# A change to a kernel

A Trainium2 kernel in raw Bass. Each change is traced through the code before it is run; then its result is given, and at the end why.

## The inputs

From the reference program:

~~~python
D_MODEL = 1024
BATCH = 1
SEQ = 256
DEPTH = 1
N_META = 16
DN_HEADS = 4
DN_HEAD_DIM = 128
DN_WIDTH = DN_HEADS * DN_HEAD_DIM
DN_CONV = 4
DN_CHUNK = 64
SB_HEADS = 8
SB_HEAD_DIM = 64
SB_WIDTH = SB_HEADS * SB_HEAD_DIM
SB_BLOCK = 128
N_BRANCH = 2
IN_COLS = 4 * DN_WIDTH + 2 * DN_HEADS + 3 * SB_WIDTH + N_BRANCH * D_MODEL
SPLIT_POINTS = [3 * DN_WIDTH, 4 * DN_WIDTH, 4 * DN_WIDTH + DN_HEADS, 4 * DN_WIDTH + 2 * DN_HEADS,
                4 * DN_WIDTH + 2 * DN_HEADS + 3 * SB_WIDTH]
COL_DN_V0 = 2 * DN_WIDTH
COL_SB_V0 = 4 * DN_WIDTH + 2 * DN_HEADS + 2 * SB_WIDTH
N_GROUPS = 4
EXPERTS_PER_GROUP = 8
TOP_K_IN_GROUP = 2
EXPERT_FF = 256
DEEPNORM_ALPHA = (2.0 * DEPTH) ** 0.25
DEEPNORM_BETA = (8.0 * DEPTH) ** -0.25
LN_EPS = 1e-5
RMS_EPS = 1e-6
DEPTH_2 = 2
N_MIXERS = 3
N_HEADS = 8
HEAD_DIM = D_MODEL // N_HEADS
ROT_DIM = HEAD_DIM // 4
ROPE_THETA = 500000.0
MOBA_BLOCK = 256
MOBA_TOPK = 3
Q_CHUNK = 16
POOL_WINDOWS = (2, 4, 8, 16)
CONV_WIDTH = 3
def setup_inputs(seed=0):
    out = dict(first_inputs(seed))
    for name, value in second_inputs(seed + 1).items():
        if name != "x":
            out[name + "_2"] = value
    return out
def setup_inputs(seed=0):
    import zlib
    import numpy as np
    out = dict(_drawn_inputs(seed))
    spreads = {}
    factors = {'b_gate': 8.0,
     'dn_norm_g': 7.009,
     'router_group_b': 8.0,
     'router_expert_b': 8.0,
     'norm_mix_2': 4.647,
     'norm_final_2': 22.976,
     'norm_mlp_2': 7.479,
     'pool_scale_2': 8.0}
    for name, (base, spread) in spreads.items():
        noise = np.random.default_rng([zlib.crc32(name.encode()), seed]).standard_normal(out[name].shape)
        drawn = base * np.exp(spread * noise) if base else spread * noise
        out[name] = __import__('jax').numpy.asarray(drawn.astype(out[name].dtype))
    for name, factor in factors.items():
        out[name] = (out[name] * factor).astype(out[name].dtype)
    return out
~~~

## The kernel

This version passes the check below. Parts that the changes do not touch are left out, as marked.

~~~python
import math
import numpy as np
import concourse.bass as bass
from concourse import mybir
F32 = mybir.dt.float32
F32R = mybir.dt.float32r
I32 = mybir.dt.int32
ALU = mybir.AluOpType
ACT = mybir.ActivationFunctionType
AX = mybir.AxisListType
P = 128
D = 1024
KD = D // P
SEQ = 256
NT = SEQ // P
META = 16
L = META + SEQ
DN_H = 4
DN_W = DN_H * 128
# ... lines 20 to 24 left out
COL_SB = COL_BA + 2 * DN_H
# ... lines 26 to 43 left out
NM = NT * DN_H + 1
# ... lines 45 to 53 left out
SMALL = {"hmask": DN_H, "idx4": NG, "desc4": NG, "desc8": NE, "freq": HALF, "eps5": 1, "eps6": 1, "one": 1, "zero": 1}
# ... lines 55 to 60 left out
def shape_constants():
# ... lines 62 to 64 left out
    same = (r // 32 == q // 32) & (r % 32 < META) & (q % 32 < META)
    put = {
# ... lines 67 to 69 left out
        "rep": (q % 32 == r) & (r < META),
        "hmask": (r // 32 == np.arange(DN_H)[None, :]) & (r % 32 < META),
# ... lines 72 to 89 left out
def build(nc, t):
    lay, const_w = const_layout()
    mm, tr = nc.tensor.matmul, nc.tensor.transpose
    act = nc.scalar.activation
    tt, ts, stt = nc.vector.tensor_tensor, nc.vector.tensor_scalar, nc.vector.scalar_tensor_tensor
# ... lines 95 to 98 left out
    def parts(name, of, col, cols):
        return nc.alloc_sbuf_tensor_at(name, [P, cols], F32R, offset=placed[of] + 4 * col)[:, :]
# ... lines 101 to 103 left out
    def S(name):
        if name not in named:
            named[name] = nc.alloc_semaphore(name)
        return named[name]
# ... lines 108 to 110 left out
        def __call__(self, ins):
            self.n += 1
            ins.then_inc(self.sem, 1)
            self.eng.wait_ge(self.sem, self.n)
    B = [nc.alloc_psum_tensor(f"bank{i}", [P, 512], F32)[:, :] for i in range(8)]
    ring = sb("ring", [P, SLOTS, UNIT])
    cst = sb("cst", [P, const_w])
    params = sb("params", [P, 4, D])
    X0 = sb("X0", [P, NT, D])
    X1 = sb("X1", [P, 2 * NT, D])
    xmeta = sb("xmeta", [META, D])
    xT = sb("xT", [P, KD, L])
    stats = sb("stats", [P, 3, 2, 6])
    mv = sb("mv", [P, 3, 2])
    small = sb("small", [P, 512])
    arena = sb("arena", [P, 19456])
    taken = {"arena": 0, "small": 0}
    def reg(cols):
        a = taken["arena"]
        taken["arena"] += cols
        assert taken["arena"] <= 19456, taken
        return arena[:, a:a + cols]
    def sm(cols):
        a = taken["small"]
        taken["small"] += cols
        assert taken["small"] <= 512
        return small[:, a:a + cols]
    def C(name, rows=P, cols=None):
        a, w = lay[name]
        return cst[0:rows, a:a + (cols or w)]
    def cube(ap, c):
        return ap.rearrange("p (c i) -> p c i", c=c)
    HALF_U = UNIT // 2
    wlo = cube(parts("w_lo", "ring", 0, SLOTS * UNIT), SLOTS)
    conv_out = cube(reg(12 * L), 12)
    sbT = cube(reg(8 * L), 8)
    sbv = cube(reg(3 * 512), 3)
    zs = cube(reg(NT * 512), NT)
    phase = taken["arena"]
    raw = cube(reg(12 * (L + 3)), 12)
    sq = cube(reg(8 * L), 8)
    taken["arena"] = phase
    AT, XI, XIT, TM, LM, LB, kdec, vb = [cube(reg(NM * P), NM) for _ in range(8)]
    QKT = cube(reg(8 * P), 8)
    kTm, vTm = reg(P), reg(P)
    gB, bB = AT, XI
    vnew, state = AT[:, 0:4, :], XI[:, 0:4, :]
    rhs, odec = TM[:, 0:4, :], (TM[:, 4:8, :], LB[:, 0:4, :])
    junk = LB[:, 4:8, :]
    used_up = conv_out.rearrange("p c t -> p (c t)")
    odT, osT, osb = [cube(used_up[:, a:a + 1024], 4) for a in (8 * L, 4 * L, 0)]
    osb = cube(used_up[:, 0:1024], NT)
    taken["arena"] = phase
    Z = reg(5120)
    SP = reg(5120)
    Z0, Z1, ZM = cube(Z[:, 0:2048], 8), cube(Z[:, 2048:3072], 8), cube(Z[0:META, 3072:5120], 8)
    SP0, SP1, SPM = cube(SP[:, 0:2048], 8), cube(SP[:, 2048:3072], 8), cube(SP[0:META, 3072:5120], 8)
    wr, rbias = cube(arena[:, 18496:18496 + KD * 36], KD), arena[:, 18784:18820]
    hiX = parts("h1_hi", "X1", NT * D, NT * D).rearrange("p (i k c) -> p i k c", i=NT, k=KD)
    loX = parts("h1_lo", "xT", 0, NT * D).rearrange("p (i k c) -> p i k c", i=NT, k=KD)
    taken["arena"] = 0
    sel = cube(parts("select", "arena", 0, NT * PAIR), NT)
    reg(NT * PAIR)
    sel_spill = cube(parts("select_spill", "arena", taken["arena"], NT * SPILL), NT)
    reg(NT * SPILL)
    selw = cube(reg(NT * PAIR), NT)
    selw_spill = cube(reg(NT * SPILL), NT)
    xs = cube(reg(KD * PAIR), KD)
    xs_spill = cube(reg(KD * SPILL), KD)
    ysb = X1[:, 0, :]
    hTs, sg, hid = X1[:, 1, 0:512], X1[:, 1, 512:512 + FF], X1[:, 1, 768:768 + FF]
    lg = cube(reg(2 * 36), 2)
    gl, exl = lg[:, :, 0:NG], lg[:, :, NG:36].rearrange("p t (g e) -> p t g e", g=NG)
    two = lambda: reg(2)
    mx, gs, gp, top1, top2, w1, w2, spill_rank, spill_w = [two() for _ in range(9)]
    gd, oh, g4 = [cube(reg(2 * NG), 2) for _ in range(3)]
    sl, sl2, oh1, oh2, e8, cmb, both = [cube(reg(2 * NE), 2) for _ in range(7)]
    picked, member, weight = [reg(2 * 32).rearrange("p (t g e) -> p t g e", t=2, g=NG) for _ in range(3)]
    outside, rank, tmp = [cube(reg(2 * 32), 2) for _ in range(3)]
    counts, over, pick = reg(32), reg(32), reg(32)
    n_over, c_max, flag_, lift, ovf = reg(1), reg(1), reg(1), reg(1), reg(2)
    assert taken["arena"] <= SPARE, taken
    ovi = sb("ovi", [P, 2], I32)
    taken["arena"] = 0
    qk = cube(reg(NT * 2 * D), NT)
    vv = cube(reg(NT * D), NT)
    qkT = cube(reg(16 * SEQ), 16)
    sc_ = cube(reg(AT_H * 3 * P), AT_H)
    pT = cube(reg(AT_H * 3 * P), AT_H)
    rope_t = [pT[:, 4:8, 0:256].rearrange("p (a h) d -> p a (h d)", a=4)[:, a, 0:256].rearrange("p (h d) -> p h d", h=16) for a in range(4)]
    bands = reg(12 * P).rearrange("p (g b t) -> p g b t", g=4, b=3)
    causal = reg(3 * P)
    taken["arena"] = 18852
    cosine, sine, ang, turn = [cube(reg(2 * HALF), 2) for _ in range(4)]
# ... lines 205 to 213 left out
    xTH = cube(parts("xT_hi", "xT", 0, KD * L), KD)
    gates = X1[:, :, :].rearrange("p (t b) d -> p t b d", t=NT)
# ... lines 216 to 224 left out
    alog, dtb = sm(DN_H), sm(DN_H)
# ... lines 226 to 231 left out
    ssq, rsd = sm(8), sm(8)
# ... lines 233 to 244 left out
    for i, (col, count) in enumerate([(0, 4), (512, 8), (1024, 12), (COL_SB, 16), (COL_SB + 512, 20), (COL_SB + 1024, 23),
                                      (COL_Z, 25)] + [(COL_G + 512 * i, 27 + 2 * i) for i in range(4)]):
        unit(wide(w_in, col), "proj", count)
# ... lines 248 to 316 left out
    def slab(u, k, n=512):
        return slot(u)[:, k * n:(k + 1) * n]
    def landed(eng, u):
        eng.wait_ge(S(f"landed{u % SLOTS}"), 32 * (u // SLOTS + 1))
    N_DN = 12
    N_FM = 20
    GATE0 = 25
    SSQ_BANK = (B[2], B[3], B[6], B[7])
    xblk = lambda i: (META + i * P, P)
# ... lines 326 to 333 left out
    def _(sp):
        def load(u, wait=True):
            if u >= SLOTS and wait:
                sp.wait_ge(S(freed[u - SLOTS][0]), freed[u - SLOTS][1])
            for a, k, src in units[u]:
                n = src.shape[2]
                sp.dma_start(slot(u)[:, a:a + k * n].rearrange("p (k n) -> p k n", k=k), src).then_inc(S(f"landed{u % SLOTS}"), 16)
# ... lines 341 to 382 left out
    def _(pool):
# ... lines 384 to 386 left out
        landed(pool, 0)
# ... lines 388 to 391 left out
        landed(pool, 3)
        for v, name in ((slot_g, "ln1_g"), (slot_b, "ln1_b")):
            pool.dma_start(v, t[name][0].rearrange("(p k) -> p k", k=KD)).then_inc(S("router_in"), 16)
        bcast(params[:, 0, :], t["ln_emb_g"], "params01_in")
        bcast(params[:, 1, :], t["ln_emb_b"], "params01_in")
        bcast(params[:, 2:4, :], t["b_gate"][0], "params23_in")
# ... lines 398 to 410 left out
        for h in range(DN_H):
            nc.gpsimd.tensor_copy(kTm[:, 32 * h:32 * h + META], conv_out[:, 4 + h, 0:META])
            last = nc.gpsimd.tensor_copy(vTm[:, 32 * h:32 * h + META], conv_out[:, 8 + h, 0:META])
# ... lines 414 to 426 left out
        bcast(params[:, 0, :], t["ln1_g"][0], "params01_in")
        bcast(params[:, 1, :], t["ln1_b"][0], "params01_in")
        pool.wait_ge(S("gate_out"), 8)
        bcast(params[:, 2, :], t["ln2_g"][0], "params23_in")
        bcast(params[:, 3, :], t["ln2_b"][0], "params23_in")
# ... lines 432 to 434 left out
        bcast(params[:, 0, :], t["pool_scale_2"][0], "params01_in")
        bcast(params[:, 1, :], t["norm_final_2"], "params01_in")
# ... lines 437 to 442 left out
    def _(pe):
# ... lines 444 to 464 left out
        for k in range(KD):
            if k >= 4:
                pe.wait_ge(S("xT_act" if k % 2 == 0 else "xT_dve"), k // 2 - 1)
            for src, r, col in [(xmeta[:, :], META, 0), (X0[:, 0, :], P, META), (X0[:, 1, :], P, META + P)]:
                last = tr(B[4 + k % 4][:, col:col + r], src[:, k * P:(k + 1) * P], ident[0:r, 0:r])
            last.then_inc(S("xT_psum"), 1)
        group = [0]
        def bank_free(n):
            if 4 <= n < GATE0 + 4:
                pe.wait_ge(S("proj_out"), n - 3)
            elif n >= GATE0 + 4:
                pe.wait_ge(S("gate_out"), n - 3 - GATE0)
        def features(u):
            landed(pe, u)
            for c in range(4):
                n = group[0]
                bank_free(n)
                for k in range(KD):
                    last = mm(B[n % 4][:, 0:L], slab(u, k)[:, c * P:(c + 1) * P], xT[:, k, :], start=(k == 0), stop=(k == KD - 1))
                last.then_inc(S("proj"), 1)
                group[0] += 1
        def tokens(u, tiles):
            landed(pe, u)
            for a, r in tiles:
                n = group[0]
                bank_free(n)
                for k in range(KD):
                    last = mm(B[n % 4][0:r, :], xT[:, k, a:a + r], slab(u, k), start=(k == 0), stop=(k == KD - 1))
                last.then_inc(S("proj"), 1)
                group[0] += 1
        landed(pe, 0)
        for k in range(KD):
            pe.wait_ge(S("xT_act" if k % 2 == 0 else "xT_dve"), k // 2 + 1)
            for c in range(4):
                last = mm(B[c][:, 0:L], slab(0, k)[:, c * P:(c + 1) * P], xT[:, k, :], start=(k == 0), stop=(k == KD - 1))
                if k == KD - 1:
                    last.then_inc(S("proj"), 1)
        group[0] = 4
# ... lines 503 to 506 left out
        for i, (a, r) in enumerate([xblk(0), xblk(1), (0, META)]):
            for k in range(KD):
                last = mm(B[4][0:r, 8 * i:8 * i + 8], xT[:, k, a:a + r], wba[:, k, :], start=(k == 0), stop=(k == KD - 1))
        last.then_inc(S("ba_psum"), 1)
        pe.wait_ge(S("ba_out"), 2)
        mm(B[4][:, 32:40], C("rep", META), ba[0:META, 2, :], start=True, stop=True).then_inc(S("ba_psum"), 1)
        for u in (3, 4):
            features(u)
        tokens(5, [xblk(0), xblk(1)])
# ... lines 516 to 522 left out
        tokens(5, [(0, META)])
        pe.wait_ge(S("ssq_ln"), 8)
        tokens(6, [xblk(0)])
# ... lines 526 to 545 left out
        tokens(6, [xblk(1)])
        pe.wait_ge(S("normed"), 8)
        pe.wait_ge(S("proj_out"), 25)
        for i in range(NT):
            for h in range(DN_H):
                a = META + i * P
                last = tr(B[i][:, h * P:(h + 1) * P], conv_out[:, 4 + h, a:a + P], ident)
            last.then_inc(S("chunk_psum"), 1)
        for i in range(NT):
            for h in range(DN_H):
                a = META + i * P
                last = tr(B[2 + i][:, h * P:(h + 1) * P], conv_out[:, 8 + h, a:a + P], ident)
            last.then_inc(S("chunk_psum"), 1)
        pe.wait_ge(S("meta_stack"), 1)
        tr(B[5][:, 0:P], kTm, ident)
        tr(B[5][:, P:2 * P], vTm, ident).then_inc(S("chunk_psum"), 1)
        pe.wait_ge(S("lb_made"), 3)
        for i in range(NT):
            for h in range(DN_H):
                k_ = conv_out[:, 4 + h, META + i * P:META + (i + 1) * P]
                last = mm((B[4], B[6])[i][:, h * P:(h + 1) * P], k_, k_, start=True, stop=True)
            last.then_inc(S("chunk_psum"), 1)
        mm(B[7][:, 0:P], kTm, kTm, start=True, stop=True).then_inc(S("chunk_psum"), 1)
        for i in range(NT):
            pe.wait_ge(S("chunk_dve"), i + 1)
            for h in range(DN_H):
                a = META + i * P
                last = mm(B[i][:, h * P:(h + 1) * P], conv_out[:, 4 + h, a:a + P], conv_out[:, h, a:a + P], start=True, stop=True)
            last.then_inc(S("chunk_psum"), 1)
        pe.wait_ge(S("chunk_dve"), 8)
        pe.wait_ge(S("chunk_act"), 3)
        pe.wait_ge(S("inverse_start"), 1)
        for lv in range(LEVELS):
            for i, part in enumerate(PARTS):
                if lv:
                    pe.wait_ge(S("inv_step"), 3 * (lv - 1) + i + 1)
                for j, c in enumerate(range(part.start, part.stop)):
                    ax = B[i if i < 2 else 6][:, j * P:(j + 1) * P]
                    last = mm(ax, AT[:, c, :], XI[:, c, :], start=True, stop=True) if lv else tr(ax, AT[:, c, :], ident)
                last.then_inc(S("inv_ax"), 1)
            for i, part in enumerate(PARTS):
                pe.wait_ge(S("inv_masked"), 3 * lv + i + 1)
                if 0 < lv < LEVELS - 1:
                    for j, c in enumerate(range(part.start, part.stop)):
                        mm((B[2], B[3], B[6][:, P:2 * P])[i][:, j * P:(j + 1) * P], XIT[:, c, :], TM[:, c, :], start=True, stop=True)
                for j, c in enumerate(range(part.start, part.stop)):
                    xax = (B[4], B[5], B[6][:, 2 * P:3 * P])[i][:, j * P:(j + 1) * P]
# ... lines 593 to 603 stand in the diff
            for h in range(DN_H):
                last = mm(B[0][:, h * P:(h + 1) * P], conv_out[:, 4 + h, a:a + P], state[:, h, :], start=True, stop=True)
            last.then_inc(S("step_psum"), 1)
            for h in range(DN_H):
                last = mm(B[5][:, h * P:(h + 1) * P], conv_out[:, h, a:a + P], state[:, h, :], start=True, stop=True)
            last.then_inc(S("step_psum"), 1)
            pe.wait_ge(S("rhs_made"), i + 1)
# ... lines 611 to 616 stand in the diff
                    last = mm(B[2][:, h * P:(h + 1) * P], kdec[:, 4 * i + h, :], vnew[:, h, :], start=True, stop=True)
                last.then_inc(S("step_psum"), 1)
            if i:
                pe.wait_ge(S("o_made"), i)
            for h in range(DN_H):
                last = mm(B[7][:, h * P:(h + 1) * P], QKT[:, 4 * i + h, :], vnew[:, h, :], start=True, stop=True)
            last.then_inc(S("step_psum"), 1)
# ... lines 624 to 629 stand in the diff
        pe.wait_ge(S("o_made"), 2)
        for g in range(4):
            for j in range(2):
                h = 2 * (2 * (g % 2) + j) + g // 2
                q_, k_ = head_qk(h)
                last = mm(B[g][:, j * SEQ:(j + 1) * SEQ], k_[:, META:META + P], q_, start=True, stop=True)
            last.then_inc(S("z_psum"), 1)
        for g in range(2):
            for j in range(4):
                q_, k_ = head_qk(2 * j + g)
# ... lines 640 to 650 stand in the diff
                last = mm(bk[0:META, j * SEQ:(j + 1) * SEQ], k_[:, 0:META], q_, start=True, stop=True)
            last.then_inc(S("z_psum"), 1)
# ... lines 653 to 659 stand in the diff
                last = tr(B[6 + i][:, k * P:(k + 1) * P], zs[:, i, k * P:(k + 1) * P], ident)
            last.then_inc(S("mix_psum"), 1)
        pe.wait_ge(S("z_out"), 6)
        pe.wait_ge(S("gate_out"), 8)
        pe.wait_ge(S("sp_made"), 1)
        pe.wait_ge(S("masked"), 2)
        for g in range(4):
            hs = slice(2 * g, 2 * g + 2)
            pair = cube(B[g], 2)
            mm(B[g], C("lower"), SP0[:, hs, :], start=True, stop=False)
            mm(pair[:, :, P:SEQ], C("ones"), SP1[:, hs, :], start=False, stop=True).then_inc(S("later_psum"), 1)
        for g in range(2):
            mm(B[4 + g], C("lower"), SP1[:, 4 * g:4 * g + 4, :], start=True, stop=True).then_inc(S("later_psum"), 1)
        for g in range(4):
            bk = B[(6, 7, 4, 5)[g]]
            if g == 0:
                pe.wait_ge(S("branch_in"), 2)
            if g >= 2:
                pe.wait_ge(S("later_out"), g + 3)
            hs = slice(2 * g, 2 * g + 2)
            mm(bk[0:META, :], C("lower", META, META), SPM[:, hs, :], start=True, stop=False)
            mm(bk[0:META, :], C("ones", P, META), SP0[:, hs, :], start=False, stop=False)
            mm(cube(bk[0:META, :], 2)[:, :, P:SEQ], C("ones", P, META), SP1[:, hs, :], start=False, stop=True).then_inc(S("later_psum"), 1)
        def branch(u, src, n, ready):
            landed(pe, u)
            pe.wait_ge(S("branch_in"), ready)
            for i in range(NT):
                for half in range(2):
                    if n < 4:
                        pe.wait_ge(S("later_out"), n + 1)
                    else:
                        pe.wait_ge(S("branch_out"), n - 3)
                    for k in range(4):
                        last = mm(B[n % 4], src[:, k, i * P:(i + 1) * P], slab(u, k, D)[:, half * 512:(half + 1) * 512], start=(k == 0), stop=(k == 3))
                    last.then_inc(S("branch"), 1)
                    n += 1
        branch(11, odT, 0, 2)
        pe.wait_ge(S("masked"), 4)
        pe.wait_ge(S("w_made"), 3)
        for k in range(4):
            for part in range(3):
                for r in range(2):
                    h, hh = 2 * k + r, 4 * r + k
# ... lines 703 to 708 left out
                    else:
                        last = mm(o, sbv[0:META, 2, vcol], ZM[:, hh, :], start=False, stop=(k % 2 == 1))
# ... lines 711 to 713 left out
        turn(gates[:, :, 0, :], "merged", 0, "four_psum")
        pe.wait_ge(S("branch_out"), 8)
        n = 0
        for half in range(2):
            landed(pe, 13 + half)
            for i in range(NT):
                for k in range(KD):
                    if n == 0 and k % 2 == 0:
                        turned(0, k // 2)
                    last = mm(B[n], xT[:, k, i * P:(i + 1) * P], slab(13 + half, k), start=(k == 0), stop=(k == KD - 1))
# ... lines 724 to 862 left out
        def attention():
# ... lines 864 to 924 left out
            for n in range(4):
                i, half = n // 2, n % 2
                u = U_TWO + 6 + half
                if i == 0:
                    landed(pe, u)
                for k in range(KD):
                    if n == 0 and k % 2 == 0:
                        turned(2, k // 2)
                    last = mm(B[n], xT[:, k, i * P:(i + 1) * P], slab(u, k), start=(k == 0), stop=(k == KD - 1))
# ... lines 934 to 994 left out
        for n in range(4):
            i = n // 2
            for g in (2 * (n % 2), 2 * (n % 2) + 1):
                turned(3, g)
                for k in range(2):
                    last = mm(B[n][:, (g % 2) * FF:(g % 2 + 1) * FF], xT[:, 2 * g + k, i * P:(i + 1) * P], slab(U_POOL, 2 * g + k, FF), start=(k == 0), stop=(k == 1))
# ... lines 1001 to 1003 left out
    def _(sc):
        line = Line(sc, "act_line")
        def four_copies(call):
            for b in (0, 2):
                sc.wait_ge(S("four_psum"), 4 * call + b + 1)
                act(xT[:, 2 * b:2 * b + 2, 0:SEQ], cube(B[4 + b], 2), ACT.Copy).then_inc(S("turned_act"), 1)
        def root(n, cols, out, scale, eps):
            line(act(lnv[:, 0:n], cols, ACT.Ln, scale=scale, bias=eps))
# ... lines 1012 to 1020 left out
        def deviation(n, cols):
            sc.wait_ge(S("var"), n)
            act(lnv[:, cols], mv[:, cols, 1], ACT.Sqrt, bias=C("eps5")).then_inc(S("std"), 1)
# ... lines 1024 to 1026 left out
        for k in range(0, KD, 2):
            sc.wait_ge(S("xT_psum"), k + 1)
            act(xT[:, k, :], B[4 + k % 4][:, 0:L], ACT.Identity, scale=by_feature["emb_g"][:, k:k + 1], bias=by_feature["emb_b"][:, k:k + 1]).then_inc(S("xT_act"), 1)
        sc.wait_ge(S("raw_pad"), 1)
        for c in range(N_DN):
            sc.wait_ge(S("proj"), c + 1)
            act(raw[:, c, 3:3 + L], B[c % 4][:, 0:L], ACT.Copy).then_inc(S("proj_out"), 1)
# ... lines 1034 to 1040 left out
        act(be, ba[:, :, 0:DN_H], ACT.Exp, scale=-1.0).then_inc(S("be_exp"), 1)
        sc.wait_ge(S("ga_abs"), 1)
        line(act(gt, gt, ACT.Exp, scale=-1.0))
        act(gt, gt, ACT.Ln, bias=C("one")).then_inc(S("ga_ln"), 1)
        sc.wait_ge(S("dn_small_in"), 48)
        act(alog, alog, ACT.Exp).then_inc(S("ga_ln"), 1)
        for c in range(8):
            sc.wait_ge(S("proj"), N_DN + c + 1)
            act(sbT[:, c, :], B[(N_DN + c) % 4][:, 0:L], ACT.Copy, scale=(SB_D ** -0.5 if c < 4 else 1.0)).then_inc(S("proj_out"), 1)
        for c in range(8):
            sc.wait_ge(S("ssq_psum"), c + 1)
            act(sq[:, c, :], SSQ_BANK[c % 4][:, 0:L], ACT.Ln, bias=C("eps6")).then_inc(S("ssq_ln"), 1)
        for c in range(8):
            sc.wait_ge(S("ssq_ln"), c + 1)
            act(sq[:, c, :], sq[:, c, :], ACT.Exp, scale=-0.5).then_inc(S("rnorm"), 1)
        sc.wait_ge(S("dec_out"), 1)
        act(ED, DEC, ACT.Exp)
        act(KF, KF, ACT.Exp)
        act(CD, DL, ACT.Exp).then_inc(S("dec_exp"), 1)
        for i, part in enumerate(PARTS):
            sc.wait_ge(S("decay_rows"), i + 1)
            act(LM[:, part, :], LM[:, part, :], ACT.Exp).then_inc(S("lm_exp"), 1)
        for n, (dst, r, f) in enumerate([(sbv[:, 0, :], P, ACT.Copy), (sbv[:, 1, :], P, ACT.Copy), (sbv[0:META, 2, :], META, ACT.Copy),
                                         (zs[:, 0, :], P, ACT.Silu), (zs[:, 1, :], P, ACT.Silu)]):
            sc.wait_ge(S("proj"), N_FM + n + 1)
            act(dst, B[(N_FM + n) % 4][0:r, :], f).then_inc(S("proj_out"), 1)
        for i in range(NT):
            sc.wait_ge(S("chunk_psum"), i + 3)
            for h in range(DN_H):
                c = 4 * i + h
                last = act(vb[:, c, :], B[2 + i][:, h * P:(h + 1) * P], ACT.Copy, scale=BE[:, c:c + 1])
            last.then_inc(S("chunk_act"), 1)
        sc.wait_ge(S("chunk_dve"), 3)
        act(vb[:, 8, :], B[5][:, P:2 * P], ACT.Copy, scale=BE[:, 8:9]).then_inc(S("chunk_act"), 1)
        sc.wait_ge(S("step_psum"), 1)
        act(vnew[:, 0, :], B[0][:, 0:P], ACT.Copy).then_inc(S("v_out"), 1)
        sc.wait_ge(S("step_psum"), 2)
        for h in range(DN_H):
            last = act(state[:, h, :], B[1 + h][:, 0:P], ACT.Copy)
        last.then_inc(S("state_first"), 1)
        for i in range(NT):
            sc.wait_ge(S("step_psum"), 5 * i + 4)
            for h in range(DN_H):
                c = 4 * i + h
                last = act(odec[i][:, h, :], B[5][:, h * P:(h + 1) * P], ACT.Copy, scale=ED[:, c:c + 1])
# ... lines 1086 to 1099 stand in the diff
        for f, kw in ((ACT.Abs, {}), (ACT.Exp, {"scale": -1.0}), (ACT.Ln, {"bias": None})):
            src, srm = (Z[:, 0:3072], Z[0:META, 3072:5120]) if f is ACT.Abs else (SP[:, 0:3072], SP[0:META, 3072:5120])
            kb = {"bias": C("one")} if "bias" in kw else kw
            km = {"bias": C("one", META)} if "bias" in kw else kw
            line(act(SP[:, 0:3072], src, f, **kb))
            if f is ACT.Ln:
                act(SP[0:META, 3072:5120], srm, f, **km).then_inc(S("sp_ln"), 1)
            else:
                line(act(SP[0:META, 3072:5120], srm, f, **km))
        for n in range(8):
            u, i = n // 2, n % 2
            g_ = gates[:, i, u // 2, (u % 2) * 512:(u % 2 + 1) * 512]
            sc.wait_ge(S("gate_out"), n + 1)
            act(g_, g_, ACT.Sigmoid).then_inc(S("gate_sig"), 1)
        for i in range(NT):
            sc.wait_ge(S("mix_psum"), i + 1)
            act(odT[:, :, i * P:(i + 1) * P], cube(B[6 + i], 4), ACT.Copy).then_inc(S("branch_in"), 1)
        sc.wait_ge(S("later_out"), 4)
        act(Z[:, 0:2048], Z[:, 0:2048], ACT.Exp).then_inc(S("w_made"), 1)
        sc.wait_ge(S("later_out"), 6)
        act(Z[:, 2048:3072], Z[:, 2048:3072], ACT.Exp).then_inc(S("w_made"), 1)
        sc.wait_ge(S("later_out"), 10)
        act(Z[0:META, 3072:5120], Z[0:META, 3072:5120], ACT.Exp).then_inc(S("w_made"), 1)
        for i in range(NT):
            sc.wait_ge(S("mix_psum"), i + 3)
            act(osT[:, 2 * i:2 * i + 2, :], cube(B[6 + i], 2), ACT.Copy).then_inc(S("branch_in"), 1)
        four_copies(0)
        warm_sqrt()
        deviation(5, slice(1, 3))
        def rounded(i):
            sc.wait_ge(S("xhat"), i + 1)
            act(hiX[:, i], X0[:, i, :].rearrange("q (p k) -> q k p", k=KD), ACT.Copy).then_inc(S("h1_round"), 1)
        rounded(0)
        for b in (0, 2):
            sc.wait_ge(S("four_psum"), 4 + b + 1)
            for k in (2 * b, 2 * b + 1):
                last = act(xs[:, k, :], B[4 + b][:, (k % 2) * SEQ:(k % 2 + 1) * SEQ], ACT.Identity, scale=by_feature["ln1_g"][:, k:k + 1], bias=by_feature["ln1_b"][:, k:k + 1])
            last.then_inc(S("turned_act"), 1)
        rounded(1)
        sc.wait_ge(S("router_dve"), 1)
        act(gd, gd, ACT.Exp).then_inc(S("router_act"), 1)
        sc.wait_ge(S("router_dve"), 3)
        act(w2, w2, ACT.Exp).then_inc(S("router_act"), 1)
        def gathered(s_, n, dst, bk, k0):
            sc.wait_ge(S("xs_psum"), total(s_, 18, 16, n + 1))
            for j in range(dst.shape[1]):
                k, w = k0 + j, dst.shape[2]
                last = act(dst[:, j, :], bk[:, j * w:(j + 1) * w], ACT.Identity, scale=slot_g[:, k:k + 1], bias=slot_b[:, k:k + 1])
# ... lines 1148 to 1151 left out
        def quad(s_, q):
# ... lines 1153 to 1161 left out
            act(hTs, B[4], ACT.Copy).then_inc(S("hT_out"), 1)
            sc.wait_ge(S("moe_unit"), down_count(s_, q))
            act(ysb[:, 0:512], B[6], ACT.Copy).then_inc(S("y_act"), 1)
# ... lines 1165 to 1178 left out
        def hi_halves(u, n):
            for i in range(2):
                half = slice(i * HALF_U, (i + 1) * HALF_U)
                act(whi[:, n % 2, half], slot(u)[:, half], ACT.Copy).then_inc(S("split_hi"), 1)
        def qkv_hi(u):
            landed(sc, U_TWO + u)
# ... lines 1185 to 1187 left out
        def turned_hi(call, scale, shift=None):
            for k in range(KD):
# ... lines 1190 to 1192 left out
                if shift is None:
                    last = act(xTH[:, k, 0:SEQ], src, ACT.Copy, scale=scale[:, k:k + 1])
# ... lines 1195 to 1212 left out
        for n in range(12):
# ... lines 1214 to 1216 left out
            act(dst, B[n % 4], ACT.Copy, scale=inv2[:, i:i + 1]).then_inc(S("qkv_out"), 1)
            if i == 1 and u < 4:
                qkv_hi(u + 2)
        for g in range(0, 8, 2):
            sc.wait_ge(S("att_psum"), g + 1)
            act(flat(qkT[:, 2 * g:2 * g + 2, :]), B[4 + g % 4], ACT.Copy).then_inc(S("qkT_act"), 1)
# ... lines 1223 to 1228 left out
        def split_hi(m, q, jj=0, first=None):
            u = mlp_base[m] + q
            sc.wait_ge(S(f"landed{u % SLOTS}"), jj * 32 + 32 * (u // SLOTS + 1))
# ... lines 1232 to 1265 left out
        for g in (0, 2):
            sc.wait_ge(S("four_psum"), 12 + g + 1)
            for c in (2 * g, 2 * g + 1):
                last = act(xT[:, c, 0:SEQ], B[4 + g][:, (c % 2) * SEQ:(c % 2 + 1) * SEQ], ACT.Copy, scale=by_feature["mix1"][:, c:c + 1])
# ... lines 1270 to 1275 left out
    def _(dve):
        line = Line(dve, "dve_line")
        def four_copies(call):
            for b in (1, 3):
                dve.wait_ge(S("four_psum"), 4 * call + b + 1)
                nc.vector.tensor_copy(xT[:, 2 * b:2 * b + 2, 0:SEQ], cube(B[4 + b], 2)).then_inc(S("turned_dve"), 1)
# ... lines 1282 to 1294 left out
        def inverse(n, cols):
            inverse_root("std", n, mv[:, cols, 1], 1.0, LN_EPS, lnv[:, cols], rst[:, cols], P, cols.stop - cols.start)
        def hat(out, x, i, r=P):
            return ts(out, x, mv[0:r, i, 0:1], rst[0:r, i:i + 1], ALU.subtract, ALU.mult)
        def inverse_rms(count, cols):
            inverse_root("std2", count, sq2[:, cols], 1.0 / D, RMS_EPS, std2[:, cols], inv2[:, cols], P, cols.stop - cols.start)
        def scaled(out, i, r, b):
            return stt(out, out, rst[0:r, i:i + 1], params[0:r, b, :], ALU.mult, ALU.add)
        line(nc.vector.memset(flat(mv), 0.0))
        tiles = [(X0[:, 0, :], P, "x0_in", 1), (X0[:, 1, :], P, "x1_in", 2), (xmeta[:, :], META, "meta_in", 0)]
# ... lines 1305 to 1315 left out
        for k in range(1, KD, 2):
            dve.wait_ge(S("xT_psum"), k + 1)
            ts(xT[:, k, :], B[4 + k % 4][:, 0:L], by_feature["emb_g"][:, k:k + 1], by_feature["emb_b"][:, k:k + 1], ALU.mult, ALU.add).then_inc(S("xT_dve"), 1)
        for c in range(N_DN):
            dve.wait_ge(S("proj_out"), c + 1)
            line(ts(conv_out[:, c, :], raw[:, c, 0:L], cw[:, 0, c:c + 1], None, ALU.mult))
            for j in range(1, CONV):
                ins = stt(conv_out[:, c, :], raw[:, c, j:j + L], cw[:, j, c:c + 1], conv_out[:, c, :], ALU.mult, ALU.add)
# ... lines 1324 to 1328 left out
        nc.vector.tensor_copy(ba[0:META, 2, :], B[4][0:META, 16:24]).then_inc(S("ba_out"), 1)
# ... lines 1330 to 1333 left out
        line(tt(gu, ba[:, :, DN_H:2 * DN_H], dtb.unsqueeze(1).broadcast_to([P, 3, DN_H]), ALU.add))
        stt(gt, gu, -1.0, gu, ALU.mult, ALU.max).then_inc(S("ga_abs"), 1)
# ... lines 1336 to 1339 left out
        line(stt(gu, gu, 0.0, gt, ALU.max, ALU.add))
        line(stt(ge, gu, -1.0, alog.unsqueeze(1).broadcast_to([P, 3, DN_H]), ALU.mult, ALU.mult))
# ... lines 1342 to 1350 left out
        for c in range(8):
            dve.wait_ge(S("rnorm"), c + 1)
            stt(conv_out[:, c, :], conv_out[:, c, :], (128 ** -0.5 if c < 4 else 1.0), sq[:, c, :], ALU.mult, ALU.mult).then_inc(S("normed"), 1)
# ... lines 1354 to 1358 left out
        for i, part in enumerate(PARTS):
            dve.wait_ge(S("row_psum"), i + 1)
            for j, c in enumerate(range(part.start, part.stop)):
                last = ts(LM[:, c, :], rowbank[i][:, j * P:(j + 1) * P], DEC[:, c:c + 1], 0.0, ALU.subtract, ALU.min)
            last.then_inc(S("decay_rows"), 1)
        dve.wait_ge(S("dec_exp"), 1)
        line(stt(NBE, BE, -1.0, ED, ALU.mult, ALU.mult))
        for i, part in enumerate(PARTS):
            n = part.stop - part.start
            dve.wait_ge(S("lm_exp"), i + 1)
            line(tt(LM[:, part, :], LM[:, part, :], masks("upper" if i < 2 else "mupper", n), ALU.mult))
            dve.wait_ge(S("row_psum"), i + 4)
            tt(flat(LB[:, part, :]), flat(LM[:, part, :]), rowbank[i][:, 0:n * P], ALU.mult).then_inc(S("lb_made"), 1)
        for i in range(NT):
            dve.wait_ge(S("chunk_psum"), i + 1)
            for h in range(DN_H):
# ... lines 1375 to 1378 left out
        ts(kdec[:, 8, :], B[5][:, 0:P], KF[:, 8:9], None, ALU.mult).then_inc(S("chunk_dve"), 1)
        dve.wait_ge(S("lb_made"), 3)
        for i, part in enumerate(PARTS):
            dve.wait_ge(S("chunk_psum"), i + 6)
            n = part.stop - part.start
            tt(flat(AT[:, part, :]), rowbank[i][:, 0:n * P], flat(LB[:, part, :]), ALU.mult).then_inc(S("chunk_dve"), 1)
        for i in range(NT):
            dve.wait_ge(S("chunk_psum"), i + 9)
            tt(flat(QKT[:, PARTS[i], :]), B[i], flat(LM[:, PARTS[i], :]), ALU.mult).then_inc(S("chunk_dve"), 1)
        dve.wait_ge(S("proj_out"), 25)
        dve.wait_ge(S("dn_small_in"), 48)
        for i in range(NT):
            last = tt(cube(zs[:, i, :], 4), cube(zs[:, i, :], 4), dng[:, :].unsqueeze(1).broadcast_to([P, 4, P]), ALU.mult)
        line(last)
        dve.wait_ge(S("inverse_start"), 1)
        for lv in range(LEVELS):
            for i, part in enumerate(PARTS):
                n = part.stop - part.start
                dve.wait_ge(S("inv_ax"), 3 * lv + i + 1)
                tt(TM[:, part, :], cube(B[i if i < 2 else 6][:, 0:n * P], n), masks(f"level{lv}", n), ALU.mult).then_inc(S("inv_masked"), 1)
            for i, part in enumerate(PARTS):
                n = part.stop - part.start
                dve.wait_ge(S("inv_xax"), 3 * lv + i + 1)
                dve.wait_ge(S("inv_masked"), 3 * lv + i + 1)
                if lv:
                    dve.wait_ge(S("inv_step"), 3 * (lv - 1) + i + 1)
                if lv < LEVELS - 1:
                    tt(flat(XI[:, part, :]), flat(XI[:, part, :]), (B[2], B[3], B[6][:, P:2 * P])[i][:, 0:n * P] if lv else flat(TM[:, part, :]), ALU.subtract)
                tt(flat(XIT[:, part, :]), flat(XIT[:, part, :]), (B[4], B[5], B[6][:, 2 * P:3 * P])[i][:, 0:n * P], ALU.subtract).then_inc(S("inv_step"), 1)
        dve.wait_ge(S("chunk_act"), 2)
        dve.wait_ge(S("state_first"), 1)
        for i in range(NT):
            dve.wait_ge(S("step_psum"), 5 * i + 3)
            for h in range(DN_H):
                c = 4 * i + h
                last = stt(rhs[:, h, :], B[0][:, h * P:(h + 1) * P], NBE[:, c:c + 1], vb[:, c, :], ALU.mult, ALU.add)
            last.then_inc(S("rhs_made"), 1)
            if i < NT - 1:
                dve.wait_ge(S("step_psum"), 5 * i + 6)
                for h in range(DN_H):
                    c = 4 * i + h
                    last = stt(state[:, h, :], state[:, h, :], CD[:, c:c + 1], B[2][:, h * P:(h + 1) * P], ALU.mult, ALU.add)
                last.then_inc(S("state_out"), 1)
# ... lines 1422 to 1433 stand in the diff
            nc.vector.tensor_copy(Z0[:, hs, P:SEQ], cube(B[g], 2)[:, :, P:SEQ])
            tt(Z0[:, hs, 0:P], cube(B[g], 2)[:, :, 0:P], masks("strict", 2), ALU.mult).then_inc(S("z_out"), 1)
# ... lines 1436 to 1446 stand in the diff
        dve.wait_ge(S("sp_ln"), 1)
        dve.wait_ge(S("z_out"), 6)
        stt(SP[0:META, 3072:5120], Z[0:META, 3072:5120], 0.0, SP[0:META, 3072:5120], ALU.max, ALU.add)
        stt(SP[:, 0:3072], Z[:, 0:3072], 0.0, SP[:, 0:3072], ALU.max, ALU.add).then_inc(S("sp_made"), 1)
        for n in range(2, 8):
            gate(n)
            if n in (3, 5):
                i = n // 2 - 1
                dve.wait_ge(S("params01_in"), 32)
                line(tt(X0[:, i, :], X0[:, i, :], params[:, 0, :], ALU.mult))
                tt(X0[:, i, :], X0[:, i, :], params[:, 1, :], ALU.add).then_inc(S("stream_made"), 1)
        for g in range(4):
            hs = slice(2 * g, 2 * g + 2)
            dve.wait_ge(S("later_psum"), g + 1)
            tt(Z0[:, hs, :], Z0[:, hs, :], cube(B[g], 2), ALU.subtract).then_inc(S("later_out"), 1)
        for g in range(2):
            dve.wait_ge(S("later_psum"), g + 5)
            hs = slice(4 * g, 4 * g + 4)
            tt(Z1[:, hs, :], Z1[:, hs, :], cube(B[4 + g], 4), ALU.subtract).then_inc(S("later_out"), 1)
        for g in range(4):
            hs = slice(2 * g, 2 * g + 2)
            dve.wait_ge(S("later_psum"), g + 7)
            tt(ZM[:, hs, :], ZM[:, hs, :], cube(B[(6, 7, 4, 5)[g]][0:META, :], 2), ALU.subtract).then_inc(S("later_out"), 1)
        dve.wait_ge(S("gate_sig"), 8)
        for n in range(8):
            br, i, half = n // 4, (n // 2) % 2, n % 2
            g_ = gates[:, i, br, half * 512:(half + 1) * 512]
            dve.wait_ge(S("branch"), n + 1)
            tt(g_, g_, B[n % 4], ALU.mult).then_inc(S("branch_out"), 1)
        for i in range(NT):
            dve.wait_ge(S("branch_out"), 6 + 2 * i)
            tt(gates[:, i, 0, :], gates[:, i, 0, :], gates[:, i, 1, :], ALU.add).then_inc(S("merged"), 1)
        four_copies(0)
        dve.wait_ge(S("stream_made"), 2)
        for n in range(4):
            half, i = n // 2, n % 2
            x = X0[:, i, half * 512:(half + 1) * 512]
            dve.wait_ge(S("mixed"), n + 1)
            line(stt(x, x, ALPHA, B[n], ALU.mult, ALU.add))
            line(nc.vector.bn_stats(stats[:, 1 + i, half, :], x))
            if half:
                nc.vector.bn_aggr(mv[:, 1 + i, :], stats[:, 1 + i, :, :].rearrange("p a b -> p (a b)")).then_inc(S("var"), 1)
        b3 = lambda a, n: a.unsqueeze(2).broadcast_to([P, 2, n])
# ... lines 1490 to 1512 left out
        line(stt(g4, gd, 0.0, b2("desc4", NG), ALU.is_equal, ALU.mult))
# ... lines 1514 to 1527 left out
        line(stt(sl2, oh1, NEG, sl, ALU.mult, ALU.add))
# ... lines 1529 to 1551 left out
        def gathered(s_, n, dst, bk, k0):
            dve.wait_ge(S("xs_psum"), total(s_, 18, 16, n + 1))
            for j in range(dst.shape[1]):
                k, w = k0 + j, dst.shape[2]
                last = ts(dst[:, j, :], bk[:, j * w:(j + 1) * w], slot_g[:, k:k + 1], slot_b[:, k:k + 1], ALU.mult, ALU.add)
# ... lines 1557 to 1566 left out
        line(stt(ovf[:, 0:1], n_over, 1.0, flag_, ALU.is_gt, ALU.max))
# ... lines 1568 to 1620 left out
        def angles():
# ... lines 1622 to 1626 left out
            for out, quarter in ((sine, 0.0), (cosine, 0.25)):
                line(ts(turn, ang, 1.0 / (2 * math.pi), quarter, ALU.mult, ALU.add))
                line(ts(turn, turn, ROUND, -ROUND, ALU.add, ALU.add))
                line(stt(out, turn, -TWO_PI[0], ang, ALU.mult, ALU.add))
                line(stt(out, turn, -TWO_PI[1], out, ALU.mult, ALU.add))
                line(stt(out, turn, -TWO_PI[2], out, ALU.mult, ALU.add))
# ... lines 1633 to 1636 left out
        for q in ORDER:
            quad(None, q)
            if q == 0:
                dve.wait_ge(S("params01_in"), 64)
                for i in range(NT):
                    line(stt(X0[:, i, :], X0[:, i, :], ALPHA, params[:, 0, :], ALU.mult, ALU.mult))
                    stt(X0[:, i, :], params[:, 1, :], ALPHA, X0[:, i, :], ALU.mult, ALU.add).then_inc(S("stream_made"), 1)
# ... lines 1644 to 1666 left out
        def turned_lo(call, scale, shift=None):
            for k in range(KD):
# ... lines 1669 to 1671 left out
                if shift is None:
                    last = stt(xTL[:, k, :], src, scale[:, k:k + 1], f32(xTH[:, k, 0:SEQ]), ALU.mult, ALU.subtract)
# ... lines 1674 to 1686 left out
        for i in range(NT):
            line(tt(X0[:, i, :], X1[:, i, :], params[:, 2, :], ALU.mult))
            tt(X0[:, i, :], X0[:, i, :], params[:, 3, :], ALU.add).then_inc(S("stream_made"), 1)
# ... lines 1690 to 1712 left out
        for h in range(AT_H):
            dve.wait_ge(S("att_psum"), h + 9)
            stt(sc_[:, h, :], B[h % 4][:, 0:3 * P], AT_D ** -0.5, causal, ALU.mult, ALU.add).then_inc(S("scores_out"), 1)
# ... lines 1716 to 1744 left out
        def mlp(m):
# ... lines 1746 to 1774 left out
            if m == 0:
                dve.wait_ge(S("params01_in"), 96)
                landed(dve, U_POOL)
                w_ = slot(U_POOL)[:, 0:KD * FF].rearrange("p (g k n) -> p g k n", g=4, k=2)
                by_column = params[:, 0, :].rearrange("p (g n) -> p g n", g=4)
# ... lines 1780 to 1783 left out
            for n in range(4):
# ... lines 1785 to 1787 left out
                ins = stt(x, B[n], inv2[:, 2 + 4 * m + i:3 + 4 * m + i], x, ALU.mult, ALU.add)
# ... lines 1789 to 1795 left out
        for g in (1, 3):
            dve.wait_ge(S("four_psum"), 12 + g + 1)
            for c in (2 * g, 2 * g + 1):
                last = ts(xT[:, c, 0:SEQ], B[4 + g][:, (c % 2) * SEQ:(c % 2 + 1) * SEQ], by_feature["mix1"][:, c:c + 1], None, ALU.mult)
            last.then_inc(S("turned_dve"), 1)
        split_lo(1, 1)
        for n in range(4):
            i, cols = n // 2, slice((n % 2) * 512, (n % 2 + 1) * 512)
            dve.wait_ge(S("pooled"), n + 1)
            ins = tt(X0[:, i, cols], X0[:, i, cols], B[n], ALU.add)
# ... lines 1806 to 1808 left out
        for i in range(NT):
            dve.wait_ge(S("std2"), 5 + i)
            inverse_rms(5 + i, slice(8 + i, 9 + i))
            stt(X1[:, i, :], X0[:, i, :], inv2[:, 8 + i:9 + i], params[:, 1, :], ALU.mult, ALU.mult).then_inc(S("out_made"), 1)
# ... lines 1813 to 1831 left out
~~~

## The check

Each version is built for the chip and then run in the instruction-level simulator with its race detector on. The run must end, and the outputs must be finite and agree with the reference within bounds. A version can fail by a data race, a semaphore race, a deadlock, NaN or inf, wrong values, a read of memory that it has not written, or a refusal by the build. The simulator fills memory that was never written with NaN and refuses most reads of bytes that still belong to an earlier tile.

## Change 1, to the kernel above

~~~diff
--- before.py
+++ after.py
@@ -593,11 +593,21 @@
                     last = mm(xax, TM[:, c, :], XIT[:, c, :], start=True, stop=True) if lv else tr(xax, TM[:, c, :], ident)
                 last.then_inc(S("inv_xax"), 1)
         pe.wait_ge(S("inv_step"), 3 * LEVELS)
+        landed(pe, 7)
+        done = [0]
+        def gate_products(n):
+            for k in range(done[0], done[0] + n):
+                last = mm(B[6], xT[:, k, META:META + P], slab(7, k), start=(k == 0), stop=(k == KD - 1))
+                if k == KD - 1:
+                    last.then_inc(S("proj"), 1)
+            done[0] += n
         mm(B[0][:, 0:P], XIT[:, 8, :], vb[:, 8, :], start=True, stop=True).then_inc(S("step_psum"), 1)
+        gate_products(1)
         pe.wait_ge(S("v_out"), 1)
         for h in range(DN_H):
             last = mm(B[1 + h][:, 0:P], kdec[32 * h:32 * h + 32, 8, :], vnew[32 * h:32 * h + 32, 0, :], start=True, stop=True)
         last.then_inc(S("step_psum"), 1)
+        gate_products(1)
         for i in range(NT):
             a = META + i * P
             pe.wait_ge(S("state_first") if i == 0 else S("state_out"), 1)
@@ -611,6 +621,7 @@
             for h in range(DN_H):
                 last = mm(B[1][:, h * P:(h + 1) * P], XIT[:, 4 * i + h, :], rhs[:, h, :], start=True, stop=True)
             last.then_inc(S("step_psum"), 1)
+            gate_products(1)
             pe.wait_ge(S("v_out"), i + 2)
             if i < NT - 1:
                 for h in range(DN_H):
@@ -624,6 +635,8 @@
         def head_qk(h):
             c, r = h // 2, 64 * (h % 2)
             return sbT[r:r + 64, c, META:L], sbT[r:r + 64, 4 + c, :]
+        gate_products(KD - done[0])
+        group[0] += 1
         pe.wait_ge(S("o_decayed"), 2)
         pe.wait_ge(S("v_out"), 3)
         pe.wait_ge(S("state_out"), 1)
@@ -640,11 +653,9 @@
                 last = mm(B[4 + g][:, j * P:(j + 1) * P], k_[:, META + P:L], q_[:, P:SEQ], start=True, stop=True)
             last.then_inc(S("z_psum"), 1)
         for g in range(4):
-            bk = B[(6, 0, 7, 1)[g]]
-            if g == 1:
-                pe.wait_ge(S("z_out"), 1)
-            if g == 3:
-                pe.wait_ge(S("z_out"), 2)
+            bk = B[(7, 0, 1, 2)[g]]
+            if g:
+                pe.wait_ge(S("z_out"), g)
             for j in range(2):
                 h = 2 * (2 * (g % 2) + j) + g // 2
                 q_, k_ = head_qk(h)
@@ -653,7 +664,8 @@
         pe.wait_ge(S("z_out"), 4)
         pe.wait_ge(S("zm_out"), 4)
         for u in range(7, 11):
-            tokens(u, [xblk(0), xblk(1)])
+            tokens(u, [xblk(0), xblk(1)] if u > 7 else [xblk(1)])
+        pe.wait_ge(S("gate_out"), 1)
         for i in range(NT):
             pe.wait_ge(S("o_normed"), i + 1)
             for k in range(4):
@@ -1086,14 +1098,14 @@
             last.then_inc(S("o_decayed"), 1)
             sc.wait_ge(S("step_psum"), 5 * i + 5)
             act(flat(vnew), B[1], ACT.Copy).then_inc(S("v_out"), 1)
+        for g in range(4):
+            sc.wait_ge(S("z_psum"), g + 7)
+            act(ZM[:, 2 * g:2 * g + 2, :], cube(B[(7, 0, 1, 2)[g]][0:META, :], 2), ACT.Copy).then_inc(S("zm_out"), 1)
         for i in range(NT):
             sc.wait_ge(S("o_made"), i + 1)
             for h in range(DN_H):
                 line(act(junk[:, h, :], odec[i][:, h, :], ACT.Square, accum_out=ssq[:, 4 * i + h:4 * i + h + 1]))
             root(4, ssq[:, 4 * i:4 * i + 4], rsd[:, 4 * i:4 * i + 4], 1.0 / 128, C("eps6")).then_inc(S("o_rstd"), 1)
-        for g in range(4):
-            sc.wait_ge(S("z_psum"), g + 7)
-            act(ZM[:, 2 * g:2 * g + 2, :], cube(B[(6, 0, 7, 1)[g]][0:META, :], 2), ACT.Copy).then_inc(S("zm_out"), 1)
         sc.wait_ge(S("z_out"), 4)
         sc.wait_ge(S("z_out"), 6)
         sc.wait_ge(S("zm_out"), 4)
@@ -1422,12 +1434,6 @@
             dve.wait_ge(S("step_psum"), 4 * i + 7)
             dve.wait_ge(S("o_decayed"), i + 1)
             tt(flat(odec[i]), flat(odec[i]), B[7], ALU.add).then_inc(S("o_made"), 1)
-        for i in range(NT):
-            dve.wait_ge(S("o_rstd"), i + 1)
-            for h in range(DN_H):
-                zh = zs[:, i, h * P:(h + 1) * P]
-                last = stt(zh, odec[i][:, h, :], rsd[:, 4 * i + h:4 * i + h + 1], zh, ALU.mult, ALU.mult)
-            last.then_inc(S("o_normed"), 1)
         for g in range(4):
             hs = slice(2 * g, 2 * g + 2)
             dve.wait_ge(S("z_psum"), g + 1)
@@ -1436,11 +1442,17 @@
         for g in range(2):
             dve.wait_ge(S("z_psum"), g + 5)
             tt(Z1[:, 4 * g:4 * g + 4, :], cube(B[4 + g], 4), masks("strict", 4), ALU.mult).then_inc(S("z_out"), 1)
+        for i in range(NT):
+            dve.wait_ge(S("o_rstd"), i + 1)
+            for h in range(DN_H):
+                zh = zs[:, i, h * P:(h + 1) * P]
+                last = stt(zh, odec[i][:, h, :], rsd[:, 4 * i + h:4 * i + h + 1], zh, ALU.mult, ALU.mult)
+            last.then_inc(S("o_normed"), 1)
         def gate(n):
             u, i = n // 2, n % 2
             cols = slice((u % 2) * 512, (u % 2 + 1) * 512)
             dve.wait_ge(S("proj"), GATE0 + n + 1)
-            tt(gates[:, i, u // 2, cols], B[(GATE0 + n) % 4], params[:, 2 + u // 2, cols], ALU.add).then_inc(S("gate_out"), 1)
+            tt(gates[:, i, u // 2, cols], B[(GATE0 + n) % 4 if n else 6], params[:, 2 + u // 2, cols], ALU.add).then_inc(S("gate_out"), 1)
         dve.wait_ge(S("params23_in"), 16)
         for n in range(2):
             gate(n)
~~~

### Trace

1. Hunks in diff order.
- PE, recurrence: `landed(pe, 7)`; `gate_products` puts gate group 25 into B[6] in pieces, reading xT and slab(7), with one `proj` increment.
- PE, loop: one more `gate_products(1)` per chunk.
- PE, after `head_qk`: the remaining products, then `group[0] += 1`.
- PE, meta scores: banks (6,0,7,1) become (7,0,1,2), with `z_out` waits for g = 1, 2, 3.
- PE, gate tokens: unit 7 keeps only xblk(1); `gate_out` 1 is awaited before the transposes into B[6+i].
- ACT: the four ZM copies move ahead of the Square/root loop.
- DVE: the `o_normed` block moves behind the Z0 and Z1 work; gate(0) reads B[6].

2. Is B[6] free when the first product starts? The inverse uses B[6] for part 2. DVE's last read there is the XIT subtraction of `B[6][:, 2 * P:3 * P]`, which raises `inv_step`, and PE waits for `3 * LEVELS`. The recurrence uses B[0], B[1..4], B[5], B[2] and B[7]; the Z scores use B[0..5]. The new meta banks are 7, 0, 1, 2. Nothing else opens a group in B[6], so the `start=(k == 0)` group survives the interleaving. Closed.

3. Product counts: 1 + 1 + 2 (i = 0, 1) = 4, then `KD - done[0]` = 4 more. k = 7 raises `proj` from 25 to 26. Then `group[0]` becomes 26, and tokens(7, [xblk(1)]) makes 27, matching unit 7's freed count of 27. Unit 7 itself can land: the units before it are freed at counts up to 25, and PE has waited for `proj_out` 25. Closed.

4. Gate banks. n = 26 uses B[2], whose last reader is ZM g = 3; n = 27 uses B[3] (z_out 4); n = 28 uses B[0] (ZM g = 1). PE has waited for `z_out` 4 and `zm_out` 4. n = 29 takes B[1] and waits for `gate_out` 29-3-25 = 1; B[1]'s last reader, ZM g = 2, is under `zm_out` 4 too. n = 30 takes B[2] after `gate_out` 2, which is gate(1) reading 26 % 4 = 2. gate(0) reads 6, as written. The transposes into B[6] follow `gate_out` 1, those into B[7] follow `zm_out` 4. Closed.

5. Meta banks. g = 0 in B[7]: DVE's last read of it is `o_made` 2, awaited. g = 1 in B[0] follows z_out 1, g = 2 in B[1] follows z_out 2, g = 3 in B[2] follows z_out 3. Each matches the DVE reader of B[g-1]. Closed.

6. Is there a cycle? PE's meta scores need z_out 1 to 3, which DVE now raises right after `o_made`, without o_rstd. ACT's ZM copies need z_psum 7 to 10 and come after `v_out` and `o_decayed`, which PE already has. ACT then does Square and root, raises `o_rstd`, and DVE makes o_normed and gate(0). PE, stopped at n = 29 on gate_out 1, needs only that chain. There is no cycle.

7. Does moving the ZM copies ahead of the Square loop touch storage that is still live? Both sets of views start at `phase`. NM = 2*4 + 1 = 9, so each of AT, XI, XIT, TM, LM, LB takes 9*128 = 1152 columns: AT 0, XI 1152, XIT 2304, TM 3456, LM 4608, LB 5760. Then `odec = (TM[:, 4:8, :], LB[:, 0:4, :])` gives odec[0] = 3968..4480 and odec[1] = 5760..6272; junk is 6272..6784.
Z is 0..5120 from the same start, and ZM is `Z[0:META, 3072:5120]`, 512 columns per g: g = 0 at 3072..3584, g = 1 at 3584..4096, g = 2 at 4096..4608, g = 3 at 4608..5120.
So ZM g = 1 overwrites odec[0] head 0 (3968..4096) and g = 2 overwrites heads 1 to 3 (4096..4480), on partitions 0 to 15.

8. Is odec[0] dead by then? Old order: ACT squared odec[0] first, and g = 1 needed z_psum 8, hence z_out 1, which DVE raised after both o_normed increments. That protected it. In the new order z_out 1 comes before o_normed, and the copies precede `act(junk[:, h, :], odec[i][:, h, :], ACT.Square, ...)`. DVE's `stt(zh, odec[i][:, h, :], ...)` comes later still, after o_rstd. So on every schedule the first 16 tokens of chunk 0 are squared and normalised from raw attention scores. `o_made` 2 lies before the copies, so nothing rewrites odec[0] afterwards.

9. Is the new write-then-read on ACT ordered? The ZM copy g = 1 raises zm_out 2. The next reader, Square with i = 0, h = 0, sits behind only `sc.wait_ge(S("o_made"), i + 1)`, and o_made was raised before the copy. ACT's wait on zm_out 4 comes after the Square loop. PE's wait on zm_out leads to `proj`, which ACT does not wait for here. So no semaphore connects the copy's completion to the Square.

10. Does ACT's queue order suffice? The Trainium skill's VectorE page warns that without a semaphore a same-engine read-after-write can be stale, names a ScalarE accumulator output used as a scale, and says the compiler treats such reads as needing a semaphore. It also measures that one intervening DVE op removes the staleness, so on silicon the g = 2 and g = 3 copies could hide it for head 0. The kernel's habit is stricter: ACT waits for `ssq_ln` c + 1 on its own earlier writes even with seven operations between, and for its own `zm_out` 4 before Abs reads ZM. The Square read lacks any such wait, so the race detector should see an unordered pair.

11. The other moved storage: ZM g = 0 lies over XIT and rhs columns, and g = 3 over LM. Their readers are PE's finished recurrence products and DVE's QKT work, both before z_psum 7. Z0 (0..2048) and Z1 (2048..3072) lie over AT, XI and XIT, finished as well, and do not reach odec, so DVE may write them before o_normed. Closed.

12. Weighing. The banks, counts and semaphores close. The fault is ZM over odec[0]: its data is wrong on every schedule, and the read that meets it first, ACT's Square, also has no wait after ACT's own write. With the race detector on, that unordered pair should stop the run before outputs are compared; if queue order were accepted as ordering, wrong values would be the result. The forecast is a failure by data race, with wrong values as the second candidate.

Verdict before the run: it fails with a data race (chance of passing: 3 in 100).

### Result

The version failed with a data race.

~~~text
RaceCondition: Single-core race (core 0)
READ(arena) without proper synchronization with prior op WRITE(arena) which is Activation instruction #104, but this READ is only synchronized with Activation instructions through #102.
Prior Instruction I-5361 : ACT Activation wait:S[z_psum]>=8 out=[dt.float32@arena_set+11584:[[19456, 16], [1, 512]]] in=[dt.float32@bank0_set:[[512, 16], [1, 512]], 0, 1, 0] func=ActivationFunctionType.Copy  update:S[zm_out]++1
Current Instruction I-5367 : ACT Activation wait:S[o_made]>=1 out=[dt.float32@arena_set+14272:[[19456, 128], [1, 128]], dt.float32@small_set+391:[[512, 128], [1, 1]]] in=[dt.float32@arena_set+11968:[[19456, 128], [1, 128]], 0, 1, 0] func=ActivationFunctionType.Square  update:S[act_line]++1
~~~

## Trying a fix

Steps 7 to 9 found it: I-5361, ZM g = 1 at arena+11584, overwrites odec[0] before Square I-5367 reads 11968. Early copies need odec[0] outside Z, so LM[:, 4:8, :]. SP also covers both odec halves: Abs needs `o_normed` 2, formerly implied by `z_out`.

~~~diff
--- before.py
+++ after.py
@@ -156,5 +156,5 @@
     gB, bB = AT, XI
     vnew, state = AT[:, 0:4, :], XI[:, 0:4, :]
-    rhs, odec = TM[:, 0:4, :], (TM[:, 4:8, :], LB[:, 0:4, :])
+    rhs, odec = TM[:, 0:4, :], (LM[:, 4:8, :], LB[:, 0:4, :])
     junk = LB[:, 4:8, :]
     used_up = conv_out.rearrange("p c t -> p (c t)")
@@ -1107,4 +1107,5 @@
                 line(act(junk[:, h, :], odec[i][:, h, :], ACT.Square, accum_out=ssq[:, 4 * i + h:4 * i + h + 1]))
             root(4, ssq[:, 4 * i:4 * i + 4], rsd[:, 4 * i:4 * i + 4], 1.0 / 128, C("eps6")).then_inc(S("o_rstd"), 1)
+        sc.wait_ge(S("o_normed"), 2)
         sc.wait_ge(S("z_out"), 4)
         sc.wait_ge(S("z_out"), 6)
~~~

LM[:, 4:8, :] is columns 5120 to 5632 after `phase`, beyond Z's end and clear of odec[1] and junk. Its last printed reader, DVE's QKT product, precedes `chunk_dve` 8, which PE awaits before the step products. The new wait sits after both `o_rstd` increments, and DVE's `o_normed` block needs nothing later from ACT, so no cycle arises. No space is added. A left-out late reader of LM is the main remaining risk. Chance of passing: 88 in 100.

The patched version passed the check.

The run confirms that the check passes with both hunks together; neither was tested alone, and the patched version was not run on a chip. The patch cures the fault and keeps the change's order: the ZM copies stay early, and the added wait puts back only the order between the `o_normed` block and Abs that the code had before the change. "SP also covers both odec halves" holds only once `odec[0]` sits in LM; in the failing version SP covers `odec[1]` alone. The try's `chunk_dve` 8 likely counts increments in left-out lines.

## Why change 1 failed

The deciding rule, behind the message, is that a read needs a wait or an explicit drain that covers the earlier write, even when both are on one engine. Before the change the ZM copies followed Square, and g = 1 needed `z_out` 1, which DVE raised after both `o_normed` blocks; that same order kept Abs off `odec[1]`. A chip would be harmed (not run): by the code, DVE's `stt` on `odec[0]` comes after all the copies, so it reads scores there on partitions 0 to 15. A wait for `zm_out` before Square would order the reported pair and still leave scores in `odec[0]`; the patch instead moves `odec[0]` off the columns that the copies write.

The trace in hindsight. The forecast was right. Steps 7 to 10 decided it: the overlap, the lost `z_out` protection, and the missing wait.

Step 12 is false in "The banks, counts and semaphores close": ACT's `z_out` 6 wait before Abs no longer covers DVE's `o_normed` reads, so SP (5120 to 8192 in its first write) can overwrite `odec[1]` at 5760 to 6272. Step 11 compared only Z with `odec` and missed it. The patched version's added wait covers it, though no run showed that race by itself.

Step 3's landing of unit 7 rested on unprinted `freed` and `SLOTS`. The message settles step 10's doubt: queue order was not accepted as ordering.

To carry over. When work is reordered between buffers carved from one arena, compute column ranges of every aliased view and recheck each wait, such as `z_out` here, that ordered the old reads only because of the old sequence.
